# A change to a kernel

A Trainium2 kernel in raw Bass. Each change is traced through the code before it is run; then its result is given, and at the end why.

## The inputs

From the reference program:

~~~python
D_MODEL = 1024
BATCH = 1
SEQ = 256
DEPTH = 2
D_FF = 2816
NORM_EPS = 1e-6
N_BRANCH = 4
GDN_HEADS = 4
GDN_DK = 64
GDN_DV = 64
GDN_CONV = 4
GDN_CHUNK = 64
S5_GROUPS = 16
S5_GROUP_WIDTH = 16
S5_STATE = 64
S5_WIDTH = S5_GROUPS * S5_GROUP_WIDTH
LRU_WIDTH = 256
LRU_BLOCKS = 4
LRU_BLOCK_WIDTH = LRU_WIDTH // LRU_BLOCKS
LRU_CONV = 4
LRU_C = 8.0
RET_HEADS = 4
RET_DK = 64
RET_DV = 64
RET_CHUNK = 128
ROPE_BASE = 10000.0
BRANCH_WIDTH = 256
IN_SPLITS = (
    GDN_HEADS * (2 * GDN_DK + GDN_DV),
    GDN_HEADS * GDN_DV,
    GDN_HEADS,
    GDN_HEADS,
    S5_WIDTH,
    LRU_WIDTH,
    LRU_WIDTH,
    RET_HEADS * RET_DK,
    RET_HEADS * RET_DK,
    RET_HEADS * RET_DV,
    RET_HEADS * RET_DV,
    N_BRANCH * D_MODEL,
)
N_IN = sum(IN_SPLITS)
kernel_name = "hybrid_gdn_s5_rglru_retnet_macaron"
F32 = jnp.float32
~~~

The reference program's inputs, by name, type and shape:

~~~text
x: float32 [1, 256, 1024]
positions: int32 [1, 256]
ffn1_norm: float32 [2, 1024]
ffn1_w_gate: float32 [2, 1024, 2816]
ffn1_w_up: float32 [2, 1024, 2816]
ffn1_w_down: float32 [2, 2816, 1024]
mix_norm: float32 [2, 1024]
w_in: float32 [2, 1024, 6920]
gdn_conv_w: float32 [2, 4, 768]
gdn_a_log: float32 [2, 4]
gdn_dt_bias: float32 [2, 4]
gdn_norm_w: float32 [2, 64]
s5_lambda_re: float32 [2, 16, 64]
s5_lambda_im: float32 [2, 16, 64]
s5_b_re: float32 [2, 16, 64, 16]
s5_b_im: float32 [2, 16, 64, 16]
s5_c_re: float32 [2, 16, 16, 64]
s5_c_im: float32 [2, 16, 16, 64]
s5_d: float32 [2, 16, 16]
s5_log_dt: float32 [2, 16]
s5_w_glu: float32 [2, 256, 256]
s5_b_glu: float32 [2, 256]
lru_conv_w: float32 [2, 4, 256]
lru_conv_b: float32 [2, 256]
lru_w_a: float32 [2, 4, 64, 64]
lru_b_a: float32 [2, 256]
lru_w_i: float32 [2, 4, 64, 64]
lru_b_i: float32 [2, 256]
lru_lambda: float32 [2, 256]
ret_norm_w: float32 [2, 256]
w_branch: float32 [2, 4, 256, 1024]
w_out: float32 [2, 1024, 1024]
ffn2_norm: float32 [2, 1024]
ffn2_w_gate: float32 [2, 1024, 2816]
ffn2_w_up: float32 [2, 1024, 2816]
ffn2_w_down: float32 [2, 2816, 1024]
final_norm: float32 [1024]
~~~

## The kernel

This version passes the check below. Parts that the changes do not touch are left out, as marked.

~~~python
import math
import numpy as np
import concourse.bass as bass
from concourse import mybir
from contextlib import ExitStack
F32 = mybir.dt.float32
F32R = mybir.dt.float32r
ALU = mybir.AluOpType
ACT = mybir.ActivationFunctionType
P = 128
SEQ, DM, DFF, DEPTH = 256, 1024, 2816, 2
KD = DM // P
# ... lines 13 to 19 stand in the diff
SLOTS = 4
SLOT = 1024
LEVELS = 6
# ... lines 23 to 26 left out
PI_C = [float(np.float32(x)) for x in (6.28125, 0.0019350051879882812, 3.0199159819567e-07)]
# ... lines 28 to 31 left out
for _name, _n in [("n1", 8), ("nm", 8), ("n2", 8), ("gconv", 24), ("dtb", 1), ("alog", 1), ("gnorm", 1),
# ... lines 33 to 35 left out
    PCOLS[_name] = (_at, _at + _n)
    _at += _n
NPAR = _at
# ... lines 39 to 46 stand in the diff
EARLY = CCOLS["bo"][0]
PROJ = ["ba", "qkv0", "qkv1", "qkv2", "lx", "ly", "su", "z", "rq", "rk", "rg", "rv"]
SLAB = 53152
# ... lines 50 to 82 left out
for _i, (_name, _, _) in enumerate(PIECES):
    UNIT_PIECES.setdefault(_name.split(".")[0], []).append(_i)
UNIT_ORDER = list(UNIT_PIECES)
PIECE_AT = {}
_at = 0
for _name, _n, _ in PIECES:
# ... lines 89 to 99 left out
LEVEL_UNITS = [()] + [("xt", "ty")] * (LEVELS - 2) + [("ty",)]
SIDE = ([("lr", "act"), ("li", "act"), ("l2q", "act"), ("l2k", "act"), ("rowt", "act"), ("eb", "act"),
         ("ktr", "dve"), ("vtr", "dve")]
        + [(n, "dve") for n in ("gb0", "gb1", "kk0", "bb0", "kk1", "bb1", "qk0", "qk1")]
        + [u for lv in range(LEVELS) for u in
           ([(f"t0_{lv}", "act"), (f"t1_{lv}", "act")]
# ... lines 106 to 112 stand in the diff
           ("ws3", "dve"), ("oi3", "act"), ("glu", "act"), ("rm", "dve"),
           ("oa0", "dve"), ("oa1", "dve"), ("rv2", "act"), ("gs", "act")])
class Units:
    def __init__(self, order, banks):
        self.order, self.banks = order, banks
        self.index = {name: i for i, (name, _) in enumerate(order)}
    def bank(self, name):
        return self.banks[self.index[name] % len(self.banks)]
    def ready(self, name):
        return self.index[name] + 1
# ... lines 123 to 125 left out
    def taken(self, name):
        i = self.index[name]
        return sum(1 for _, e in self.order[:i + 1] if e == self.order[i][1])
def trunk(nc, weights, params, consts, positions, x_in, y_out):
    ctx = ExitStack()
    with ctx:
# ... lines 132 to 134 left out
        def sb(name, cols, dt=F32, over=None, skip=0):
            if over is None:
# ... lines 137 to 139 left out
            else:
                place[name] = place[over] + skip
# ... lines 142 to 147 stand in the diff
        whi, wlo = sb("whi", SLOTS * SLOT, F32R), sb("wlo", SLOTS * SLOT, F32R)
        cst = sb("cst", NCST)
        par = sb("par", NPAR)
        wide = sb("wide", 32 * SEQ)[:].rearrange("p (k t) -> p k t", k=32)
        hh = two("hh", MF, dt=F32R, over="wide")
# ... lines 153 to 157 left out
        qkv = two("qkv", 6)
# ... lines 159 to 162 left out
        flat8 = two("flat8", 8)
        brh = sb("brh", 8 * SEQ, F32R, over="flat8")[:].rearrange("p (n k t) -> p n k t", n=NB, k=2)
# ... lines 165 to 178 stand in the diff
        brl = [two("brl0", dt=F32R, over="qkv"), two("brl1", dt=F32R, over="qkv", skip=2 * SEQ),
# ... lines 180 to 191 stand in the diff
        ybank = psum[7]
        once = {n: nc.alloc_semaphore(n) for n in ("small_loads", "x_load", "tables_load", "pre_dve", "remainders", "pre_act", "pre_pool", "fin_dve", "fin_act",
                                                   "fin_pe", "stored")}
        per_layer = {}
        def S(name):
            if name not in per_layer:
                per_layer[name] = nc.alloc_semaphore(name)
            return per_layer[name]
        def par_(name, a=0, b=None):
            lo, hi = PCOLS[name]
            return par[:, lo + a:(lo + b if b is not None else hi)]
# ... lines 203 to 210 stand in the diff
        ones = cst_("one").to_broadcast([P, P])
        sm = {}
        for i, n in enumerate(["dt", "lrdt", "th", "mag", "n1", "r1", "r2", "sn", "cs", "ai", "nr", "den", "cre",
# ... lines 214 to 217 left out
        one_col = cst_("one")
# ... lines 219 to 257 left out
                link(nc.vector.tensor_scalar(ang, ang, cst_("freq"), None, ALU.mult))
# ... lines 259 to 273 left out
        with nc.Fori(0, DEPTH) as layer:
            with nc.Block() as block:
                @block.sync
                def _(sp):
                    layer_params = params[bass.ds(layer, 1), :, :].rearrange("a p n -> (a p) n")
                    sp.dma_start(par[:, 0:NORMS], layer_params[:, 0:NORMS]).then_inc(S("norms"), 16)
                    for i, (name, n, _) in enumerate(PIECES):
                        if i >= RAW_SLOTS:
                            sp.wait_ge(*low_ready(i - RAW_SLOTS))
                        at = PIECE_AT[name]
# ... lines 284 to 288 left out
                def _(pe):
                    mm = nc.tensor.matmul
# ... lines 291 to 303 left out
                    def side_bank(name):
                        if side.previous(name):
                            who = side.previous(name)
                            pe.wait_ge(S(f"side_{who[1]}"), side.taken(who[0]))
                        return side.bank(name)
# ... lines 309 to 387 left out
                    pe.wait_ge(S("rows"), 1)
# ... lines 389 to 411 left out
                    for unit, q0 in (("ktr", 2), ("vtr", 4)):
                        ps = side_bank(unit)
                        for j in range(2):
                            for t in range(2):
                                last = nc.tensor.transpose(ps[:, j * 256 + t * P:j * 256 + (t + 1) * P], qkv[:, q0 + t, j * P:(j + 1) * P], ident)
# ... lines 417 to 434 stand in the diff
                    gate(1)
                    against_k("kk0", 2, 0)
# ... lines 437 to 443 left out
                    def s5_in(s):
# ... lines 445 to 447 left out
                        mm(ps[:, SEQ:512], par_("sbi", c, c + P)[r], su[r, s // 4, :], start=True, stop=True).then_inc(S("side"), 1)
                    def s5_out(s):
# ... lines 450 to 454 left out
                        mm(o, par_("sci", s * 32, s * 32 + 32), xs[:, 1, :], start=False, stop=True, tile_position=(0, q)).then_inc(S("s5y"), 1)
                    pe.wait_ge(S("main_act"), main.taken("su"))
                    for lv in range(LEVELS):
                        for hp in range(2):
                            if lv == 0:
                                pe.wait_ge(S("y_first"), hp + 1)
                            else:
                                pe.wait_ge(S("lowc"), 2 * lv + hp + 1)
                            if lv == 1:
                                pe.wait_ge(S("side_act"), side.taken(f"t{hp}_0"))
                            if lv > 1:
                                pe.wait_ge(S("side_dve"), side.taken(f"xt{hp}_{lv - 1}"))
# ... lines 467 to 476 stand in the diff
                            if lv:
                                pe.wait_ge(S("side_act"), side.taken(f"t{hp}_{lv}"))
                            if lv > 1:
                                pe.wait_ge(S("side_dve"), side.taken(f"ty{hp}_{lv - 1}"))
                            for n in LEVEL_UNITS[lv]:
                                ps = side_bank(f"{n}{hp}_{lv}")
# ... lines 483 to 489 stand in the diff
                            s5_in(2 * lv + 1)
                        if 0 < lv < 5:
                            s5_out(2 * lv - 2)
                            s5_out(2 * lv - 1)
                        if lv == 4:
                            pe.wait_ge(S("main_act"), main.taken("rv"))
                            for unit, src in (("rotq", rq), ("rotk", rk)):
                                ps = side_bank(unit)
                                for t in range(2):
                                    last = mm(ps[:, t * SEQ:(t + 1) * SEQ], cst_("perm"), src[:, t, :], start=True, stop=True)
                                last.then_inc(S("side"), 1)
                    gate(10)
                    pe.wait_ge(S("side_dve"), side.taken(f"ty1_{LEVELS - 1}"))
                    ps = side_bank("u")
                    for h in range(NH):
# ... lines 505 to 519 stand in the diff
                            pe.wait_ge(S("side_act"), side.taken("u"))
                        else:
                            pe.wait_ge(S("side_dve"), side.taken(f"ws{n}"))
                        ps = side_bank(f"su{n}")
                        for t in range(2):
                            last = mm(ps[:, t * P:(t + 1) * P], kdec[r, j, t * P:(t + 1) * P], uu[r, j, t * P:(t + 1) * P], start=True, stop=True)
                        last.then_inc(S("side"), 1)
                    def from_state(n):
# ... lines 528 to 534 stand in the diff
                        last.then_inc(S("side"), 1)
                        ps = side_bank(f"oi{n}")
                        for t in range(2):
                            last = mm(ps[:, t * 64:(t + 1) * 64], state[:, t, :], qdec[:, t, c], start=True, stop=True)
                        last.then_inc(S("side"), 1)
                    def scores(h):
                        t, r = h // 2, slice(64 * (h % 2), 64 * (h % 2) + 64)
                        ps = side_bank(f"sc{h}")
                        mm(ps[:, 0:SEQ], rk[r, t, 0:P], rq[r, t, :], start=True, stop=True)
                        mm(ps[:, SEQ:384], rk[r, t, P:SEQ], rq[r, t, P:SEQ], start=True, stop=True).then_inc(S("side"), 1)
# ... lines 545 to 562 left out
                    pe.wait_ge(S("side_dve"), side.taken("sc3"))
# ... lines 564 to 573 left out
                    ps = side_bank("glu")
                    for o in range(2):
                        for k in range(2):
                            c = k * 256 + o * P
                            last = mm(ps[:, o * SEQ:(o + 1) * SEQ], par_("wglu", c, c + P), tmpE[:, k, :], start=(k == 0), stop=(k == 1))
                    last.then_inc(S("side"), 1)
                    pe.wait_ge(S("side_act"), side.taken("ro"))
# ... lines 581 to 591 stand in the diff
                    half("g13", 1)
                    pe.wait_ge(S("go_sq"), 1)
                    means("gs", tmpD)
# ... lines 595 to 614 left out
                def _(act):
# ... lines 616 to 647 left out
                    def rms(norm, which):
                        for j, unit in enumerate((f"ssq{norm}a", f"ssq{norm}b")):
                            act.wait_ge(S("main"), main.ready(unit))
# ... lines 651 to 655 left out
                    def silus(f, ms):
                        for m in ms:
                            ahead(f"gu{f}_{m}")
                            act.wait_ge(S("main"), main.ready(f"gu{f}_{m}"))
# ... lines 660 to 702 left out
                    for i in range(3):
                        ahead(f"qkv{i}")
                        act.wait_ge(S("main"), main.ready(f"qkv{i}"))
                        A(qkvp[:, 2 * i:2 * i + 2, 3:], halves(main.bank(f"qkv{i}")[:]), ACT.Identity).then_inc(S("main_act"), 1)
# ... lines 707 to 712 left out
                    def copied(unit, dst):
                        ahead(unit)
                        act.wait_ge(S("main"), main.ready(unit))
                        A(dst, halves(main.bank(unit)[:]), ACT.Identity).then_inc(S("main_act"), 1)
# ... lines 717 to 721 left out
                    A(qkvp[:, :, 3:], qkv, ACT.Tanh, scale=0.5).then_inc(S("conv_t"), 1)
# ... lines 723 to 726 left out
                    A(mx_sq[:, 0:2, :], qkv[:, 0:2, :], ACT.Square, scale=0.5).then_inc(S("qk_sq"), 1)
                    A(mx_sq[:, 2:4, :], qkv[:, 2:4, :], ACT.Square, scale=0.5).then_inc(S("qk_sq"), 1)
                    ahead("rq")
                    for unit, dst, hb in (("lr", tmpB, hba), ("li", tmpD, hbi)):
                        act.wait_ge(S("side"), side.ready(unit))
                        A(dst[:, 0, :], side.bank(unit)[:, 0:SEQ], ACT.Tanh, scale=0.5, bias=hb[:, 0:1])
                        A(dst[:, 1, :], side.bank(unit)[:, SEQ:512], ACT.Tanh, scale=0.5, bias=hb[:, 1:2]).then_inc(S("side_act"), 1)
# ... lines 734 to 741 left out
                    for unit, dst in (("l2q", mx_sq[:, 0:2, :]), ("l2k", mx_sq[:, 2:4, :])):
                        act.wait_ge(S("side"), side.ready(unit))
                        A(dst, halves(side.bank(unit)[:]), ACT.Sqrt, scale=float(DH), bias=eps_col).then_inc(S("side_act"), 1)
# ... lines 745 to 750 left out
                    act.wait_ge(S("side"), side.ready("rowt"))
                    A(rowT, halves(side.bank("rowt")[:, 0:SEQ]), ACT.Identity).then_inc(S("side_act"), 1)
                    copied("rv", rv)
                    def gate(i):
                        ahead(f"g{i}")
                        act.wait_ge(S("main"), main.ready(f"g{i}"))
# ... lines 757 to 760 left out
                        A(gates[:, 2 * i:2 * i + 2, :], halves(main.bank(f"g{i}")[:]), ACT.Tanh, scale=0.5).then_inc(S("main_act"), 1)
                    ahead("g0")
                    act.wait_ge(S("side"), side.ready("eb"))
                    A(egb, halves(side.bank("eb")[:]), ACT.Exp).then_inc(S("side_act"), 1)
# ... lines 765 to 768 left out
                    for hp in range(2):
                        act.wait_ge(S("side_dve"), side.taken(f"gb{hp}"))
                        A(flat(dec)[:, hp, :], flat(dec)[:, hp, :], ACT.Exp).then_inc(S("dec"), 1)
                    gate(1)
                    gate(2)
                    gate(3)
# ... lines 775 to 789 stand in the diff
                        A(go[:, :, 64 * n:64 * n + 64], halves(side.bank(f"oi{n}")[:, 0:P]), ACT.Identity).then_inc(S("side_act"), 1)
                    inter(1)
# ... lines 792 to 795 left out
                    act.wait_ge(S("side"), side.ready("ro"))
                    A(tmpB, halves(side.bank("ro")[:]), ACT.Identity).then_inc(S("side_act"), 1)
# ... lines 798 to 800 left out
                    act.wait_ge(S("side"), side.ready("glu"))
                    A(tmpF[:, 0, :], side.bank("glu")[:, 0:SEQ], ACT.Tanh, scale=0.25, bias=hbg[:, 0:1])
                    A(tmpF[:, 1, :], side.bank("glu")[:, SEQ:512], ACT.Tanh, scale=0.25, bias=hbg[:, 1:2]).then_inc(S("side_act"), 1)
                    act.wait_ge(S("side_dve"), side.taken("rm"))
                    A(tmpC, tmpB, ACT.Square).then_inc(S("ro_sq"), 1)
                    act.wait_ge(S("side_dve"), side.taken("oa1"))
                    A(tmpD, go, ACT.Square).then_inc(S("go_sq"), 1)
                    act.wait_ge(S("side"), side.ready("rv2"))
                    A(tmpC, halves(side.bank("rv2")[:]), ACT.Sqrt, bias=eps_col).then_inc(S("side_act"), 1)
# ... lines 810 to 813 left out
                    act.wait_ge(S("side"), side.ready("gs"))
                    A(tmpD, halves(side.bank("gs")[:]), ACT.Sqrt, bias=eps_col).then_inc(S("side_act"), 1)
# ... lines 816 to 826 left out
                def _(pool):
                    tt = nc.gpsimd.tensor_tensor
                    def low_parts(names):
                        for i in [i for i in BY_POOL if PIECES[i][0].split(".")[0] in names]:
                            pool.wait_ge(S("high"), i + 1)
                            tt(slot(wlo, i), slot(raw, i), r32(slot(whi, i)), ALU.subtract).then_inc(S("low_pool"), 1)
                    def low_inputs(which):
                        for k in range(1, KD, 2):
                            pool.wait_ge(S("xh"), which * KD + k + 1)
                            tt(xl[:, k, :], flat8[:, k, :], r32(xh[:, k, :]), ALU.subtract).then_inc(S("normed_pool"), 1)
                    def low_branch(n, src):
                        pool.wait_ge(S("branch_high"), {2: 1, 1: 2}[n])
                        tt(brl[n], src, r32(brh[:, n]), ALU.subtract).then_inc(S(f"branch{n}"), 1)
                    def level_blocks(lv):
                        for hp in range(2):
                            if lv == 0:
                                pool.wait_ge(S("side_dve"), side.taken(f"qk{hp}"))
                            elif lv == 1:
                                pool.wait_ge(S("y_first"), hp + 1)
# ... lines 846 to 852 stand in the diff
                        if s >= 1:
                            pool.wait_ge(S("s5x"), s)
                        if s >= 2:
                            pool.wait_ge(S("s5y"), s - 1)
                        tt(xs, ss, over(cosE[:, s, :], 2), ALU.mult)
                        tt(s5n, ss, over(sinE[:, s, :], 2), ALU.mult).then_inc(S("pool"), 1)
                        pool.wait_ge(S("pool"), s + 1)
                        tt(xs[:, 0, :], xs[:, 0, :], s5n[:, 1, :], ALU.subtract)
                        tt(xs[:, 1, :], xs[:, 1, :], s5n[:, 0, :], ALU.add).then_inc(S("s5x"), 1)
# ... lines 862 to 879 left out
                    tt(ta, tb, ta, ALU.subtract).then_inc(S("turns"), 1)
# ... lines 881 to 884 left out
                    tt(tb, tb, ta, ALU.subtract).then_inc(S("turns"), 1)
                    low_inputs(1)
                    low_parts(PROJ + [f"g{i}" for i in range(4)])
                    pool.wait_ge(once["tables_load"], 16)
# ... lines 889 to 895 stand in the diff
                            level_blocks(lv + 1)
                        if lv + 2 == LEVELS:
                            pool.wait_ge(S("lowc"), 2 * LEVELS)
                            nc.gpsimd.memset(state, 0.0).then_inc(S("state_zero"), 1)
# ... lines 900 to 903 left out
                    pool.wait_ge(S("side_dve"), side.taken("su2"))
# ... lines 905 to 910 left out
                def _(dve):
# ... lines 912 to 918 left out
                    def split_to(n):
                        for i in [i for i in BY_DVE if split[0] <= i < n]:
                            dve.wait_ge(S("high"), i + 1)
                            V.tensor_tensor(slot(wlo, i), slot(raw, i), r32(slot(whi, i)), ALU.subtract).then_inc(S("low_dve"), 1)
# ... lines 923 to 925 left out
                    def low_input(which, k):
                        if k % 2 == 0:
                            dve.wait_ge(S("xh"), which * KD + k + 1)
                            V.tensor_tensor(xl[:, k, :], flat8[:, k, :], r32(xh[:, k, :]), ALU.subtract).then_inc(S("normed_dve"), 1)
                    def normed(norm, which, wname):
                        dve.wait_ge(S("main_act"), main.taken(f"ssq{norm}b"))
                        V.reciprocal(inv_rms, rms_col).then_inc(S("inv_rms"), 1)
                        dve.wait_ge(S("main"), main.ready(f"inv{norm}"))
# ... lines 934 to 940 left out
                    def low_hidden(f, m):
                        dve.wait_ge(S("hh"), MF * (f - 1) + m + 1)
                        V.tensor_tensor(hl[:, m, :], tmpC[:, m % 2, :], r32(hh[:, m, :]), ALU.subtract).then_inc(S("hidden"), 1)
# ... lines 944 to 955 left out
                    def down(units, scale):
                        for j, unit in enumerate(units):
                            ahead(unit)
                            dve.wait_ge(S("main"), main.ready(unit))
# ... lines 960 to 966 left out
                    one = cst_("one").to_broadcast([P, SEQ])
# ... lines 968 to 1045 left out
                        last = V.tensor_tensor_scan(tmpC[:, 0, c], cst_("one").to_broadcast([P, 64]), tmpC[:, 1, c], 0.0, ALU.mult, ALU.add)
# ... lines 1047 to 1057 left out
                    V.tensor_copy(rows[96:100, :], tmpF[96:100, 1, :]).then_inc(S("rows"), 1)
# ... lines 1059 to 1088 left out
                    V.scalar_tensor_tensor(qkv, qkvp[:, :, 3:], 1.0, qkv, ALU.add, ALU.mult).then_inc(S("silu_q"), 1)
# ... lines 1090 to 1092 left out
                    dve.wait_ge(S("side_act"), side.taken("li"))
# ... lines 1094 to 1113 left out
                    dve.wait_ge(S("side_act"), side.taken("l2k"))
# ... lines 1115 to 1118 left out
                    V.scalar_tensor_tensor(qkv[:, 2:4, :], qkv[:, 2:4, :], 0.5, mx_sq[:, 2:4, :], ALU.mult, ALU.mult).then_inc(S("k_normed"), 1)
# ... lines 1120 to 1124 left out
                    dve.wait_ge(S("side_act"), side.taken("eb"))
                    V.tensor_tensor(qdec, qkv[:, 0:2, :], egb, ALU.mult).then_inc(S("dve_q"), 1)
                    dve.wait_ge(S("side"), side.ready("ktr"))
                    dve.wait_ge(S("side_act"), side.taken("rowt"))
# ... lines 1129 to 1136 left out
                    last.then_inc(S("side_dve"), 1)
                    dve.wait_ge(S("side"), side.ready("vtr"))
# ... lines 1139 to 1141 left out
                    last.then_inc(S("side_dve"), 1)
                    def branch(n, src):
                        link(V.tensor_copy(brh[:, n], src))
                        V.tensor_tensor(brl[n], src, r32(brh[:, n]), ALU.subtract).then_inc(S(f"branch{n}"), 1)
                    ahead("g1")
                    dve.wait_ge(once["tables_load"], 16)
                    for hp in range(2):
                        ps = side.bank(f"gb{hp}")
# ... lines 1150 to 1172 stand in the diff
                        if s:
                            dve.wait_ge(S("s5s"), s)
                        V.tensor_tensor(tmpA, ps, over(cosE[:, s, :], 2), ALU.mult)
                        V.tensor_tensor(tmpB, ps, over(sinE[:, s, :], 2), ALU.mult).then_inc(S("side_dve"), 1)
                        dve.wait_ge(S("side_dve"), side.taken(f"pq{s}"))
                        V.tensor_tensor(tmpA[:, 0, :], tmpA[:, 0, :], tmpB[:, 1, :], ALU.add)
                        link(V.tensor_tensor(tmpA[:, 1, :], tmpA[:, 1, :], tmpB[:, 0, :], ALU.subtract))
# ... lines 1180 to 1187 left out
                    for lv in range(LEVELS):
                        ahead(f"g{4 + lv}")
                        for hp in range(2):
                            for n in LEVEL_UNITS[lv]:
# ... lines 1192 to 1198 stand in the diff
                        if lv == 4:
                            dve.wait_ge(S("s5s"), NST)
                            for i, (unit, src) in enumerate((("rotq", rq), ("rotk", rk))):
                                dve.wait_ge(S("side"), side.ready(unit))
                                if i:
                                    dve.wait_ge(S("rotated"), i)
                                V.tensor_tensor(tmpA, halves(side.bank(unit)[:]), over(ropes, 2), ALU.mult).then_inc(S("side_dve"), 1)
                                link(V.tensor_tensor(src, src, over(ropec, 2), ALU.mult))
                                dve.wait_ge(S("side_dve"), side.taken(unit))
# ... lines 1208 to 1215 left out
                    def state_up(n):
                        ps = side.bank(f"su{n}")
                        dve.wait_ge(S("side"), side.ready(f"su{n}"))
# ... lines 1219 to 1229 left out
                        last.then_inc(S("side_dve"), 1)
                    def values(n):
                        r, j = slice(64 * (n % 2), 64 * (n % 2) + 64), n // 2
                        dve.wait_ge(S("side"), side.ready(f"ws{n}"))
                        V.tensor_tensor(uu[r, j, :], uu[r, j, :], side.bank(f"ws{n}")[r, 0:256], ALU.subtract).then_inc(S("side_dve"), 1)
                    def masked(h):
                        dve.wait_ge(S("side"), side.ready(f"sc{h}"))
                        mask = cst_("rmask", SEQ * h, SEQ * (h + 1))
                        V.tensor_tensor(scm[:, h, 0:SEQ], side.bank(f"sc{h}")[:, 0:SEQ], mask, ALU.mult)
                        V.tensor_tensor(scm[:, h, SEQ:384], side.bank(f"sc{h}")[:, SEQ:384], mask[:, 0:P], ALU.mult).then_inc(S("side_dve"), 1)
# ... lines 1240 to 1256 left out
                    dve.wait_ge(S("side_act"), side.taken("ro"))
                    dve.wait_ge(S("side"), side.ready("rm"))
# ... lines 1259 to 1272 stand in the diff
                    V.tensor_scalar(tmpF, tmpF, 0.25, None, ALU.mult).then_inc(S("s5_done"), 1)
                    dve.wait_ge(S("side_act"), side.taken("rv2"))
# ... lines 1275 to 1281 left out
                    dve.wait_ge(S("side_act"), side.taken("gs"))
# ... lines 1283 to 1294 left out
                    def low_merged(m):
                        dve.wait_ge(S("sum_high"), m + 1)
                        V.tensor_tensor(xl[:, m, :], ret[:, m, :], r32(xh[:, m, :]), ALU.subtract).then_inc(S("merged"), 1)
                    for m in range(KD):
# ... lines 1299 to 1302 left out
                        for ab, t in enumerate(pair_ab):
                            unit = f"mg{m}{'ab'[ab]}"
                            dve.wait_ge(S("main"), main.ready(unit))
                            V.scalar_tensor_tensor(t, gbr[:, 2 * ab:2 * ab + 2, m, :], 1.0, halves(main.bank(unit)[:]), ALU.add, ALU.mult).then_inc(S("main_dve"), 1)
# ... lines 1307 to 1347 left out
                    nc.vector.scalar_tensor_tensor(ret[:, k, :], x[:, k, :], cst_("fnorm", k, k + 1), psum[2][:, 0:SEQ], ALU.mult, ALU.mult).then_inc(once["fin_dve"], 1)
# ... lines 1349 to 1379 left out
        pair(f"qkv{i}", tiles(col["qkv"][:, 256 * i:256 * i + 256]))
# ... lines 1381 to 1394 left out
def _params(a, l):
    p = np.zeros((P, NPAR), np.float32)
    def put(name, v):
        lo, hi = PCOLS[name]
        p[:, lo:hi] = v.reshape(P, hi - lo)
# ... lines 1400 to 1437 left out
def _constants(fnorm):
    c = np.zeros((P, NCST), np.float32)
    def put(name, v):
        lo, hi = CCOLS[name]
        c[:, lo:hi] = np.asarray(v, np.float64).reshape(P, hi - lo)
    i = np.arange(P)
# ... lines 1444 to 1453 stand in the diff
    for r in range(P):
        if r % 64 < 32:
            perm[r + 32, r] = -1.0
        else:
            perm[r - 32, r] = 1.0
    put("perm", perm)
    rmask = np.zeros((P, 4, SEQ))
# ... lines 1461 to 1487 left out
~~~

## The check

Each version is built for the chip and then run in the instruction-level simulator with its race detector on. The run must end, and the outputs must be finite and agree with the reference within bounds. A version can fail by a data race, a semaphore race, a deadlock, NaN or inf, wrong values, a read of memory that it has not written, or a refusal by the build. The simulator fills memory that was never written with NaN and refuses most reads of bytes that still belong to an earlier tile.

## Change 1, to the kernel above

~~~diff
--- before.py
+++ after.py
@@ -13,7 +13,8 @@
 MF = DFF // P
 NB = 4
 NH, DH = 4, 64
-NCH = SEQ // 64
+CH = 64
+NCH = SEQ // CH
 NST = 8
 EPS = 1e-6
 RAW_SLOTS = 3
@@ -39,8 +40,8 @@
 NORMS = PCOLS["gconv"][0]
 CCOLS = {}
 _at = 0
-for _name, _n in [("ident", 128), ("one", 1), ("freq", 1), ("fnorm", 8), ("bo", 128), ("incl", 128),
-                  ("lev", 128 * LEVELS), ("perm", 128), ("rmask", 4 * 256)]:
+for _name, _n in [("ident", 128), ("one", 1), ("freq", 1), ("fnorm", 8), ("bo", 128), ("ident2", 64), ("incl", 64),
+                  ("lev", 64 * LEVELS), ("perm", 128), ("rmask", 4 * 256)]:
     CCOLS[_name] = (_at, _at + _n)
     _at += _n
 NCST = _at
@@ -106,7 +107,7 @@
             + [(f"{n}{hp}_{lv}", "dve") for hp in range(2) for n in LEVEL_UNITS[lv]]
             + [(f"pq{s}", "dve") for s in ([2 * lv, 2 * lv + 1] if lv < 4 else [])]
             + ([("rotq", "dve"), ("rotk", "dve")] if lv == 4 else []))]
-        + [("u", "act"), ("w", "act"),
+        + [("u", "act"), ("w0", "act"), ("w1", "act"),
            ("su0", "dve"), ("sc0", "dve"), ("sc1", "dve"),
            ("ws1", "dve"), ("oi1", "act"), ("su1", "dve"), ("sc2", "dve"), ("sc3", "dve"),
            ("ws2", "dve"), ("oi2", "act"), ("su2", "dve"), ("ro", "act"),
@@ -142,6 +143,8 @@
             return nc.alloc_sbuf_tensor_at(name, [P, cols], dt, offset=base + 4 * place[name])
         def two(name, n=2, t=SEQ, dt=F32, over=None, skip=0):
             return sb(name, n * t, dt, over, skip)[:].rearrange("p (k t) -> p k t", k=n)
+        def halves(ap, n=2):
+            return ap.rearrange("p (k t) -> p k t", k=n)
         x = sb("x", KD * SEQ)[:].rearrange("p (k t) -> p k t", k=KD)
         xh, xl = two("xh", KD, dt=F32R), two("xl", KD, dt=F32R)
         raw = sb("raw", RAW_SLOTS * SLOT)
@@ -165,14 +168,16 @@
         big = sb("big", 24 * SEQ)
         hl = two("hl", MF, dt=F32R, over="big")
         def mats(i):
-            return big[:, i * 8 * P:(i + 1) * 8 * P].rearrange("p (h t j c) -> p h t j c", h=2, t=2, j=2)
+            return big[:, i * 8 * CH:(i + 1) * 8 * CH].rearrange("p (h t j c) -> p h t j c", h=2, t=2, j=2)
         dec, attn, low, my, mx, mt = (mats(i) for i in range(6))
         lowc = dec
         flat = lambda m: m.rearrange("p h t j c -> p h (t j c)")
+        half_rows = [slice(CH * b, CH * b + CH) for b in range(2)]
         kbe, kdec, vb = (qkvp[:, 2 * i:2 * i + 2, 3:] for i in range(3))
-        uu = big[:, 22 * SEQ:24 * SEQ].rearrange("p (k t) -> p k t", k=2)
-        wT = big[:, 8 * SEQ:10 * SEQ].rearrange("p (k t) -> p k t", k=2)
-        state = big[:, 10 * SEQ:11 * SEQ].rearrange("p (t c) -> p t c", t=2)
+        mx_sq = halves(big[:, 12 * SEQ:16 * SEQ], 4)
+        scm = halves(big[:, 12 * SEQ:12 * SEQ + 4 * 384], 4)
+        uu, wT = halves(big[:, 18 * SEQ:20 * SEQ]), halves(big[:, 20 * SEQ:22 * SEQ])
+        state = halves(big[:, 22 * SEQ:23 * SEQ])
         egb, qdec = two("egb"), two("qdec")
         rows, rowT = two("rows", 1)[:, 0, :], two("rowT", 2, P)
         tmpA, tmpB, tmpC, tmpD, tmpE, tmpF = (two("tmp" + c) for c in "ABCDEF")
@@ -180,12 +185,10 @@
                two("brl2", dt=F32R, over="egb"), two("brl3", dt=F32R, over="qkv", skip=4 * SEQ)]
         small = sb("small", 176)
         ropec, ropes = two("ropec", 1)[:, 0, :], two("ropes", 1)[:, 0, :]
-        mx_sq = mx.rearrange("p h t j c -> p (h t j c)").rearrange("p (k t) -> p k t", k=4)
         turns_a, turns_b = flat8, ret
         squared = flat8
         s5n = lxp[:, :, 3:]
         go = ly
-        scm = big[:, 16 * SEQ:16 * SEQ + 4 * 384].rearrange("p (h c) -> p h c", h=4)
         psum = [ctx.enter_context(nc.psum_tensor(f"bank{i}", [P, 512], F32)) for i in range(8)]
         main = Units(MAIN, psum[0:4])
         side = Units(SIDE, psum[4:7])
@@ -203,8 +206,10 @@
         def cst_(name, a=0, b=None):
             lo, hi = CCOLS[name]
             return cst[:, lo + a:(lo + b if b is not None else hi)]
-        def halves(ap, n=2):
-            return ap.rearrange("p (k t) -> p k t", k=n)
+        def by_chunk(ap):
+            return ap.rearrange("p t (j b c) -> p t j b c", j=2, b=2)
+        def per_pair(bank):
+            return bank[:, 0:SEQ].rearrange("p (t j c) -> p t j c", t=2, j=2)
         def over(ap, n):
             return ap.unsqueeze(1).to_broadcast([P, n, ap.shape[-1]])
         ident, bo = cst_("ident"), cst_("bo")
@@ -417,18 +422,22 @@
                         last.then_inc(S("side"), 1)
                     def over_all(unit, row, hp):
                         ps = side_bank(unit)
+                        at = rows.rearrange("p (j b c) -> p j b c", j=2, b=2)
                         for t in range(2):
                             h = 2 * t + hp
-                            last = mm(ps[:, t * SEQ:(t + 1) * SEQ], ident[:, row + h:row + h + 1].to_broadcast([P, P]), rows, start=True, stop=True)
+                            for b in range(2):
+                                last = mm(halves(ps[half_rows[b], t * P:(t + 1) * P]), ident[:, row + h:row + h + 1].to_broadcast([P, CH]),
+                                          at[:, :, b, :], start=True, stop=True)
                         last.then_inc(S("side"), 1)
                     def against_k(unit, q0, hp):
                         ps = side_bank(unit)
                         r = slice(64 * hp, 64 * hp + 64)
                         for t in range(2):
                             for j in range(2):
-                                c = slice(j * P, (j + 1) * P)
-                                o = (t * 2 + j) * P
-                                last = mm(ps[:, o:o + P], qkv[r, 2 + t, c], qkv[r, q0 + t, c], start=True, stop=True)
+                                for b in range(2):
+                                    c = slice(j * P + b * CH, j * P + b * CH + CH)
+                                    o = (t * 2 + j) * CH
+                                    last = mm(ps[half_rows[b], o:o + CH], qkv[r, 2 + t, c], qkv[r, q0 + t, c], start=True, stop=True)
                         last.then_inc(S("side"), 1)
                     over_all("gb0", 0, 0)
                     over_all("gb1", 0, 1)
@@ -467,10 +476,9 @@
                             ps = side_bank(f"t{hp}_{lv}")
                             for i in range(4):
                                 t, j = i // 2, i % 2
-                                if lv == 0:
-                                    last = nc.tensor.transpose(ps[:, i * P:(i + 1) * P], my[:, hp, t, j, :], ident)
-                                else:
-                                    last = mm(ps[:, i * P:(i + 1) * P], lowc[:, hp, t, j, :], mx[:, hp, t, j, :], start=True, stop=True)
+                                for rb in half_rows:
+                                    a, b = (my[rb, hp, t, j, :], cst_("ident2")[rb]) if lv == 0 else (lowc[rb, hp, t, j, :], mx[rb, hp, t, j, :])
+                                    last = mm(ps[rb, i * CH:(i + 1) * CH], a, b, start=True, stop=True)
                             last.then_inc(S("side"), 1)
                         gate(4 + lv)
                         for hp in range(2):
@@ -483,7 +491,8 @@
                                 for i in range(4):
                                     t, j = i // 2, i % 2
                                     a, b = (my, mt) if n == "xt" else (mt, my)
-                                    last = mm(ps[:, i * P:(i + 1) * P], a[:, hp, t, j, :], b[:, hp, t, j, :], start=True, stop=True)
+                                    for rb in half_rows:
+                                        last = mm(ps[rb, i * CH:(i + 1) * CH], a[rb, hp, t, j, :], b[rb, hp, t, j, :], start=True, stop=True)
                                 last.then_inc(S("side"), 1)
                         if lv < 4:
                             s5_in(2 * lv)
@@ -505,15 +514,17 @@
                         t, hp = h // 2, h % 2
                         for j in range(2):
                             o = j * 256 + h * DH
-                            last = mm(ps[:, o:o + DH], my[:, hp, t, j, :], vb[:, j, h * DH:(h + 1) * DH], start=True, stop=True)
+                            for rb in half_rows:
+                                last = mm(ps[rb, o:o + DH], my[rb, hp, t, j, :], vb[rb, j, h * DH:(h + 1) * DH], start=True, stop=True)
                     last.then_inc(S("side"), 1)
-                    ps = side_bank("w")
-                    for h in range(NH):
-                        t, hp = h // 2, h % 2
-                        for j in range(2):
-                            o = t * SEQ + j * P
-                            last = mm(ps[64 * hp:64 * hp + 64, o:o + P], kbe[:, j, h * DH:(h + 1) * DH], my[:, hp, t, j, :], start=True, stop=True)
-                    last.then_inc(S("side"), 1)
+                    for b, rb in enumerate(half_rows):
+                        ps = side_bank(f"w{b}")
+                        for h in range(NH):
+                            t, hp = h // 2, h % 2
+                            for j in range(2):
+                                o = (t * 2 + j) * CH
+                                last = mm(ps[64 * hp:64 * hp + 64, o:o + CH], kbe[rb, j, h * DH:(h + 1) * DH], my[rb, hp, t, j, :], start=True, stop=True)
+                        last.then_inc(S("side"), 1)
                     def state_up(n):
                         j, r = n // 2, slice(64 * (n % 2), 64 * (n % 2) + 64)
                         if n == 0:
@@ -528,7 +539,7 @@
                         r0 = 64 * (n % 2)
                         c = slice(64 * n, 64 * n + 64)
                         pe.wait_ge(S("side_dve"), side.taken(f"su{n - 1}"))
-                        pe.wait_ge(S("side_act"), side.taken("w"))
+                        pe.wait_ge(S("side_act"), side.taken("w1"))
                         ps = side_bank(f"ws{n}")
                         for t in range(2):
                             last = mm(ps[r0:r0 + 64, t * P:(t + 1) * P], wT[:, t, c], state[:, t, :], start=True, stop=True)
@@ -581,11 +592,13 @@
                     means("rm", tmpB)
                     half("g13", 0)
                     pe.wait_ge(S("side_dve"), side.taken("ws3"))
-                    for j in range(2):
-                        ps = side_bank(f"oa{j}")
+                    for b, rb in enumerate(half_rows):
+                        ps = side_bank(f"oa{b}")
                         for h in range(NH):
                             t, q = h // 2, 64 * (h % 2)
-                            last = mm(ps[q:q + 64, t * P:(t + 1) * P], uu[:, j, h * DH:(h + 1) * DH], attn[:, h % 2, t, j, :], start=True, stop=True)
+                            for j in range(2):
+                                o = (t * 2 + j) * CH
+                                last = mm(ps[q:q + 64, o:o + CH], uu[rb, j, h * DH:(h + 1) * DH], attn[rb, h % 2, t, j, :], start=True, stop=True)
                         last.then_inc(S("side"), 1)
                     pe.wait_ge(S("ro_sq"), 1)
                     means("rv2", tmpC)
@@ -775,15 +788,16 @@
                     for lv in range(LEVELS):
                         for hp in range(2):
                             act.wait_ge(S("side"), side.ready(f"t{hp}_{lv}"))
-                            A(flat(mt if lv else mx)[:, hp, :], side.bank(f"t{hp}_{lv}")[:], ACT.Identity).then_inc(S("side_act"), 1)
+                            A(flat(mt if lv else mx)[:, hp, :], side.bank(f"t{hp}_{lv}")[:, 0:SEQ], ACT.Identity).then_inc(S("side_act"), 1)
                         gate(4 + lv)
                     gate(10)
                     act.wait_ge(S("s5gin"), 1)
                     A(tmpE, tmpE, ACT.Tanh, scale=GELU_C).then_inc(S("s5gt"), 1)
                     act.wait_ge(S("side"), side.ready("u"))
                     A(uu, halves(side.bank("u")[:]), ACT.Identity).then_inc(S("side_act"), 1)
-                    act.wait_ge(S("side"), side.ready("w"))
-                    A(wT, halves(side.bank("w")[:]), ACT.Identity).then_inc(S("side_act"), 1)
+                    for b in range(2):
+                        act.wait_ge(S("side"), side.ready(f"w{b}"))
+                        A(by_chunk(wT)[:, :, :, b, :], per_pair(side.bank(f"w{b}")), ACT.Identity).then_inc(S("side_act"), 1)
                     gate(11)
                     def inter(n):
                         act.wait_ge(S("side"), side.ready(f"oi{n}"))
@@ -846,7 +860,7 @@
                             else:
                                 pool.wait_ge(S("side"), side.ready(f"t{hp}_{lv - 1}"))
                             tt(lowc[:, hp].rearrange("p t j c -> p (t j) c"), low[:, hp].rearrange("p t j c -> p (t j) c"),
-                               over(cst_("lev", lv * P, (lv + 1) * P), 4), ALU.mult).then_inc(S("lowc"), 1)
+                               over(cst_("lev", lv * CH, (lv + 1) * CH), 4), ALU.mult).then_inc(S("lowc"), 1)
                     def s5_back(s):
                         ss, xs = (tmpC, tmpD)[s % 2], (tmpE, tmpF)[s % 2]
                         pool.wait_ge(S("s5s"), s + 1)
@@ -889,7 +903,7 @@
                     level_blocks(0)
                     for hp in range(2):
                         pool.wait_ge(S("lowc"), hp + 1)
-                        tt(my[:, hp].rearrange("p t j c -> p (t j) c"), over(ident, 4), lowc[:, hp].rearrange("p t j c -> p (t j) c"),
+                        tt(my[:, hp].rearrange("p t j c -> p (t j) c"), over(cst_("ident2"), 4), lowc[:, hp].rearrange("p t j c -> p (t j) c"),
                            ALU.subtract).then_inc(S("y_first"), 1)
                     for lv in range(LEVELS):
                         if lv + 1 < LEVELS:
@@ -1150,23 +1164,23 @@
                         dve.wait_ge(S("side"), side.ready(f"gb{hp}"))
                         for t in range(2):
                             for j in range(2):
-                                o = (t * 2 + j) * P
+                                o = (t * 2 + j) * CH
                                 h = 2 * t + hp
-                                last = V.tensor_scalar(dec[:, hp, t, j, :], ps[:, o:o + P], rowT[:, j, h:h + 1], 0.0, ALU.subtract, ALU.min)
+                                last = V.tensor_scalar(dec[:, hp, t, j, :], ps[:, o:o + CH], rowT[:, j, h:h + 1], 0.0, ALU.subtract, ALU.min)
                         last.then_inc(S("side_dve"), 1)
                     tj = lambda m, hp: m[:, hp].rearrange("p t j c -> p (t j) c")
                     for hp in range(2):
                         dve.wait_ge(S("dec"), hp + 1)
                         link(V.tensor_tensor(tj(dec, hp), tj(dec, hp), over(cst_("incl"), 4), ALU.mult))
                         dve.wait_ge(S("side"), side.ready(f"kk{hp}"))
-                        V.tensor_tensor(flat(low)[:, hp, :], side.bank(f"kk{hp}")[:], flat(dec)[:, hp, :], ALU.mult).then_inc(S("side_dve"), 1)
+                        V.tensor_tensor(flat(low)[:, hp, :], side.bank(f"kk{hp}")[:, 0:SEQ], flat(dec)[:, hp, :], ALU.mult).then_inc(S("side_dve"), 1)
                         dve.wait_ge(S("side_dve"), side.taken(f"kk{hp}"))
                         dve.wait_ge(S("side"), side.ready(f"bb{hp}"))
-                        V.tensor_tensor(flat(low)[:, hp, :], side.bank(f"bb{hp}")[:], flat(low)[:, hp, :], ALU.mult).then_inc(S("side_dve"), 1)
+                        V.tensor_tensor(flat(low)[:, hp, :], side.bank(f"bb{hp}")[:, 0:SEQ], flat(low)[:, hp, :], ALU.mult).then_inc(S("side_dve"), 1)
                     ahead("g2")
                     for hp in range(2):
                         dve.wait_ge(S("side"), side.ready(f"qk{hp}"))
-                        V.tensor_tensor(flat(attn)[:, hp, :], side.bank(f"qk{hp}")[:], flat(dec)[:, hp, :], ALU.mult).then_inc(S("side_dve"), 1)
+                        V.tensor_tensor(flat(attn)[:, hp, :], side.bank(f"qk{hp}")[:, 0:SEQ], flat(dec)[:, hp, :], ALU.mult).then_inc(S("side_dve"), 1)
                     def s5_state(s):
                         ps = halves(side.bank(f"pq{s}")[:])
                         dve.wait_ge(S("side"), side.ready(f"pq{s}"))
@@ -1192,7 +1206,7 @@
                                 m = mx if n == "xt" else my
                                 unit = f"{n}{hp}_{lv}"
                                 dve.wait_ge(S("side"), side.ready(unit))
-                                V.tensor_tensor(flat(m)[:, hp, :], flat(m)[:, hp, :], side.bank(unit)[:], ALU.subtract).then_inc(S("side_dve"), 1)
+                                V.tensor_tensor(flat(m)[:, hp, :], flat(m)[:, hp, :], side.bank(unit)[:, 0:SEQ], ALU.subtract).then_inc(S("side_dve"), 1)
                         if lv < 4:
                             s5_state(2 * lv)
                             s5_state(2 * lv + 1)
@@ -1259,14 +1273,12 @@
                     V.tensor_tensor(tmpB, tmpB, halves(side.bank("rm")[:]), ALU.subtract).then_inc(S("side_dve"), 1)
                     ahead("g13")
                     dve.wait_ge(S("side_act"), side.taken("oi3"))
-                    for j in range(2):
-                        dve.wait_ge(S("side"), side.ready(f"oa{j}"))
-                        ps = halves(side.bank(f"oa{j}")[:, 0:256])
-                        if j == 0:
-                            V.tensor_copy(go[:, :, 0:64], ps[:, :, 0:64])
-                            V.tensor_tensor(go[:, :, 64:P], go[:, :, 64:P], ps[:, :, 64:P], ALU.add).then_inc(S("side_dve"), 1)
-                        else:
-                            V.tensor_tensor(go[:, :, P:SEQ], go[:, :, P:SEQ], ps, ALU.add).then_inc(S("side_dve"), 1)
+                    dve.wait_ge(S("side"), side.ready("oa0"))
+                    ps = per_pair(side.bank("oa0"))
+                    V.tensor_copy(by_chunk(go)[:, :, 0, 0, :], ps[:, :, 0, :])
+                    V.tensor_tensor(by_chunk(go)[:, :, 1, 0, :], by_chunk(go)[:, :, 1, 0, :], ps[:, :, 1, :], ALU.add).then_inc(S("side_dve"), 1)
+                    dve.wait_ge(S("side"), side.ready("oa1"))
+                    V.tensor_tensor(by_chunk(go)[:, :, :, 1, :], by_chunk(go)[:, :, :, 1, :], per_pair(side.bank("oa1")), ALU.add).then_inc(S("side_dve"), 1)
                     dve.wait_ge(S("side_act"), side.taken("glu"))
                     dve.wait_ge(S("s5g"), 1)
                     link(V.scalar_tensor_tensor(tmpF, tmpF, 1.0, tmpE, ALU.add, ALU.mult))
@@ -1444,10 +1456,11 @@
     put("ident", np.eye(P))
     put("one", np.ones(P))
     put("bo", (i[:, None] // 64 == i[None] // 64) / 64.0)
-    put("incl", (i[:, None] // 64 == i[None] // 64) & (i[:, None] <= i[None]))
+    m, cc = i[:, None] % CH, np.arange(CH)[None]
+    put("ident2", m == cc)
+    put("incl", m <= cc)
     lev = []
     for s in (1, 2, 4, 8, 16, 32):
-        m, cc = i[:, None], i[None]
         lev.append((m // (2 * s) == cc // (2 * s)) & (m % (2 * s) < s) & (cc % (2 * s) >= s))
     put("lev", np.stack(lev, axis=1))
     perm = np.zeros((P, P))
~~~

### Trace

1. The hunks, in order.
   - `CH` is named.
   - The constants gain `ident2` (64); `incl` drops to 64 columns and `lev` to 64 per level.
   - Side unit `w` becomes `w0`, `w1`.
   - `halves` moves earlier.
   - `big` is laid out again.
   - The old `mx_sq` and `scm` go, and `by_chunk` and `per_pair` arrive.
   - PE: `over_all`, `against_k`, t/xt/ty, u, w and oa use 64-row blocks.
   - ACT: narrower bank reads and a two-part `wT` copy.
   - Pool: masks and `ident2`.
   - DVE: widths and the `go` sums.
   - Host: the new tables.

2. Layout of `big` (24·256 = 6144 columns). `mats(i)` is 8·64 = 512 columns, so six fill 0..3071, ending at 12·SEQ. `mx_sq` is 3072..4095, `scm` 3072..4607, `uu` 4608..5119, `wT` 5120..5631, `state` 5632..5887. Among the ranges listed, only `mx_sq` and `scm` overlap. `mx_sq` ends its use before `k_normed`; `scm` is written by `masked(h)` after `sc{h}`, far later in DVE's own stream and behind PE's reads for `l2k`. The earlier aliases of `uu`, `wT` and `state` with other matrices are gone, so this removes hazards.

3. Does `hl` (columns 0..5631) meet the moved buffers? Its first-half readers are PE matmuls ahead of the projections on PE; `mx_sq` is written after the convolution of those projections, and `wT` after `w0`. The Trainium skill's TensorE page says matmuls start and complete in program order, so a PE semaphore for a later unit covers the earlier reads. The second-half `hl` writes follow the merge, which follows `oa`, `ro` and `gs`. `state` lies outside `hl`. Closed.

4. Constants. `EARLY = CCOLS["bo"][0]` is unmoved, and `ident2` stands after `bo`, hence in the later load. Who waits before reading it? Pool has `pool.wait_ge(once["tables_load"], 16)` before `level_blocks(0)` and the `my` write. PE reads `cst_("ident2")[rb]` only after `pe.wait_ge(S("y_first"), hp + 1)`, raised by Pool after that wait. DVE waits for `tables_load` before `incl`. Old level 0 used the early `ident`, but the chain covers the new read.

5. Values of the tables. `m = i % 64`, `cc` = 0..63. Partition 70 gives m = 6, so `ident2[70,6]` is 1, local identity in each half. `incl` is m <= cc; the old same-chunk test is implied. For s = 32, `m // 64` and `cc // 64` are both 0 and the test is m < 32, cc >= 32. The stack is [128,6,64], which reshapes to 384 = 64·6. `over(..., 4)` gives [128,4,64], matching `(t j) c`.

6. `over_all`: for t=0, b=1 the output is `ps[64:128, 0:128]` as [64,2,64]; the moving operand is `rows` [128, j, 64] at b=1. Partition 64+m, j, c therefore holds time 128j+64+c. The DVE reads `o = (t*2+j)*64` and subtracts `rowT[:, j, h]`, whose partition 64+m is time 128j+64+m. They agree. At t=1 the columns are 128..255, so 0..255 are written on all partitions.

7. `against_k`: hp=1, t=1, j=1, b=1 uses time slice 192..255, output `ps[64:128, 192:256]`. Both operands start at partition 64 and the row tile is the same for both b, while output quadrants differ. Reads of `[:, 0:SEQ]` match the eight written blocks. No unwritten column is read.

8. Levels. At lv=0, `mm` with `my[rb]` stationary and `ident2[rb]` moving gives the block transpose. At lv=1 it is `lowc[rb]` transposed times `mx[rb]`; the old full 128-row product had zero cross blocks, so each 64-row product equals it. Bank columns are i·64, i=3 giving 192..255, and ACT copies `[:, 0:SEQ]` to `flat(mt if lv else mx)[:, hp, :]`, 256 wide. At lv=5 only `ty` runs. The waits around these are untouched.

9. Do row tiles collide? In t/xt/ty and u, block 0 reads rows 0..63 and writes partitions 0..63; block 1 uses 64..127 for both. Different row tiles write one bank, but different quadrants. The PSUM page quotes a warning against different row tiles in one bank, and its measured collision is one bank × quadrant; a different quadrant measured clean for pairs of engines. In w and oa, one bank takes one row tile only (`w{b}`, `oa{b}`), both hp halves being columns of the array. Without that split, both row tiles would hit the same quadrants. A residual doubt remains for two row tiles in different quadrants, but no line or rule shown makes it an error in the simulator. All have `start=True, stop=True` with no accumulation, so cleared bits harm nothing.

10. Unit order. SIDE and PE both issue u, w0, w1, su0. With three banks, w0 follows ty0_5, w1 follows ty1_5, su0 follows u, sc0 follows w0, sc1 follows w1. ACT drains u, w0, w1 consecutively before `gate(11)`, so PE's waits for them need nothing later. From ws1 on every index is shifted by one, so pairs such as sc3 after oi1 stay as before. Counts come from `taken` and `ready`. No cycle is found, and `from_state` waits for `w1`, the later ACT increment, which covers `w0`.

11. `wT`: `w1`, t=1, j=0 holds columns 128..191, stored at `by_chunk(wT)[:, 1, 0, 1, :]`, time 64..127. `from_state(1)` reads `wT[:, t, 64:128]`. Correct, and both halves of every chunk pair are written. The destination has three free dimensions (2,2,64), and t and j steps are 256 and 128.

12. `oa`: b=0 holds chunks 0 and 2, b=1 holds chunks 1 and 3. DVE copies chunk 0 into `go`, adds to chunk 2, then adds to chunks 1 and 3. ACT's `inter(n)` wrote chunks 1, 2, 3, and `taken("oi3")` is awaited first. Each add has one PSUM input, as the Trainium skill's PSUM page requires for VectorE. Two increments remain, one per unit, and the second add touches chunks disjoint from the first.

13. Forecast. No fault is found. The riskiest new access is two row tiles writing one bank in t/xt/ty and u; `ps[rb, ...]` keeps them in separate quadrants. The early read of `ident2` is closed by `y_first` behind `tables_load`. The version should pass.

Verdict before the run: it passes the check (chance of passing: 85 in 100).

### Result

The version passed the check.

## Why change 1 passed

A near version failed with a data race:

~~~text
PsumBankConflict: PSUM bank conflict (core 0): PE WRITE(bank4) and the earlier PE WRITE(bank4) both use PSUM bank 4, partitions 0-31, and nothing orders them: the earlier instruction is PE instruction #3063 and engine PE is only synchronized with PE instructions through #2998. PSUM collision: two Tensor Engine matmuls from different row tiles (stationary operands at SBUF partitions 0 and 64, tiling mode 64x64) write the same PSUM bank quadrant (partitions 0-63 and 0-63) without ordering. The PE array runs different row tiles of one tiling mode concurrently; on trn2 this is NRT error 1004 (PSUM_COLLISION) at 4 or more fp32 columns per matmul and silently wrong sums at 1-2 columns.
[cut]
~~~

From that version to this one (the hunks that bear on the fault; 4 others are left out):

~~~diff
--- before.py
+++ after.py
@@ -108,5 +108,5 @@
             + [(f"pq{s}", "dve") for s in ([2 * lv, 2 * lv + 1] if lv < 4 else [])]
             + ([("rotq", "dve"), ("rotk", "dve")] if lv == 4 else []))]
-        + [("u", "act"), ("w", "act"),
+        + [("u", "act"), ("w0", "act"), ("w1", "act"),
            ("su0", "dve"), ("sc0", "dve"), ("sc1", "dve"),
            ("ws1", "dve"), ("oi1", "act"), ("su1", "dve"), ("sc2", "dve"), ("sc3", "dve"),
@@ -514,12 +518,12 @@
                                 last = mm(ps[rb, o:o + DH], my[rb, hp, t, j, :], vb[rb, j, h * DH:(h + 1) * DH], start=True, stop=True)
                     last.then_inc(S("side"), 1)
-                    ps = side_bank("w")
-                    for h in range(NH):
-                        t, hp = h // 2, h % 2
-                        for j in range(2):
-                            for b, rb in enumerate(half_rows):
-                                o = t * SEQ + j * P + b * CH
+                    for b, rb in enumerate(half_rows):
+                        ps = side_bank(f"w{b}")
+                        for h in range(NH):
+                            t, hp = h // 2, h % 2
+                            for j in range(2):
+                                o = (t * 2 + j) * CH
                                 last = mm(ps[64 * hp:64 * hp + 64, o:o + CH], kbe[rb, j, h * DH:(h + 1) * DH], my[rb, hp, t, j, :], start=True, stop=True)
-                    last.then_inc(S("side"), 1)
+                        last.then_inc(S("side"), 1)
                     def state_up(n):
                         j, r = n // 2, slice(64 * (n % 2), 64 * (n % 2) + 64)
@@ -589,10 +593,10 @@
                     half("g13", 0)
                     pe.wait_ge(S("side_dve"), side.taken("ws3"))
-                    for j in range(2):
-                        ps = side_bank(f"oa{j}")
+                    for b, rb in enumerate(half_rows):
+                        ps = side_bank(f"oa{b}")
                         for h in range(NH):
                             t, q = h // 2, 64 * (h % 2)
-                            for b, rb in enumerate(half_rows):
-                                o = t * P + b * CH
+                            for j in range(2):
+                                o = (t * 2 + j) * CH
                                 last = mm(ps[q:q + 64, o:o + CH], uu[rb, j, h * DH:(h + 1) * DH], attn[rb, h % 2, t, j, :], start=True, stop=True)
                         last.then_inc(S("side"), 1)
~~~

The place most easily broken is the product units whose contraction half and output half are chosen independently, such as `w` and `oa`. The stationary `kbe[rb, ...]` or `uu[rb, ...]` starts at partition 0 or 64, which sets the row tile, while the output goes to `ps[64 * hp:64 * hp + 64, ...]` or `ps[q:q + 64, ...]`. With both `rb` in one bank, row tiles 0 and 64 write the same quadrants.

The near version did that: `for b, rb in enumerate(half_rows)` stood innermost under `side_bank("w")` and `side_bank(f"oa{j}")`. Its message reports bank4, operands at partitions 0 and 64, tiling mode 64x64, both writing partitions 0-63; that is likely the `w` or an `oa` unit at `hp` (or `q`) 0. The message states the rule, and the PSUM skill page agrees that two row tiles of one tiling mode in one bank × quadrant collide; PE order does not help.

Here `for b, rb in enumerate(half_rows)` is outermost, with `ps = side_bank(f"w{b}")` and `ps = side_bank(f"oa{b}")`, so each bank receives one row tile. In t, xt, ty and u, `ps[rb, ...]` ties output half to row half, so different row tiles write different quadrants. `by_chunk` and `per_pair` put the split results back in order.

On a chip. No chip run of this version is shown, and a pass in the simulator leaves that open.

The trace in hindsight. The forecast was right. Step 9 decided it: it named the row-tile collision and the one-bank-per-`rb` split. Step 2's "so this removes hazards" tells only half: the aliases with the matrices do go, but `uu` (4608..5119) now aliases `hl`, which spans 0..5631. In the old layout `uu` began at 22·256 = 5632, outside `hl`. `wT` lay inside `hl` before (2048..2559) and still does (5120..5631). Step 3 treats the `hl` overlap for `mx_sq` and `wT` and does not name `uu`. Step 2 is also wrong in "`mx_sq` ends its use before `k_normed`": the instruction that raises `k_normed` itself reads `mx_sq[:, 2:4, :]`. Step 8's "At lv=5 only `ty` runs" holds between `xt` and `ty` only, since `t0_5` and `t1_5` run too.

The pass settles step 9's doubt for the simulator: different row tiles in different quadrants of one bank are accepted. It also bears out the orderings of `mx_sq`, `uu` and `wT`, whose waits stand partly in left-out lines; steps 2 and 3 rested on those, as did step 4's later load of `ident2`.

To carry over. When matmuls are cut into 64-row blocks, list for each PSUM bank the stationary operand's start partition and the output's quadrants: matmuls from different row tiles of one tiling mode must not write one bank quadrant without ordering, even though all are on PE.
